# A change to a kernel

A Trainium2 kernel in raw Bass. Each change is traced through the code before it is run; then its result is given, and at the end why.

## The inputs

From the reference program:

~~~python
D_MODEL = 1024
BATCH = 1
SEQ = 1024
DEPTH = 1
HEAD = 64
RMS_EPS = 1e-6
A_WIDTH = D_MODEL
A_HEADS = A_WIDTH // HEAD
DECAY_LORA = 64
ICL_LORA = 64
GATE_LORA = 128
VRES_LORA = 32
A_COLS = 3 * A_WIDTH + DECAY_LORA + ICL_LORA + GATE_LORA
A_SPLITS = (A_WIDTH, 2 * A_WIDTH, 3 * A_WIDTH, 3 * A_WIDTH + DECAY_LORA, 3 * A_WIDTH + DECAY_LORA + ICL_LORA)
GN_EPS = 64e-5
DILATION_GROUPS = ((128, 1), (512, 4), (2048, 16))
B_HEADS_PER_GROUP = 4
B_HEADS = B_HEADS_PER_GROUP * len(DILATION_GROUPS)
B_WIDTH = B_HEADS * HEAD
B_OUT = B_HEADS_PER_GROUP * HEAD
B_COLS = 3 * B_WIDTH
DIL_BLOCK = 128
ROPE_THETA = 10000.0
C_WIDTH = D_MODEL
C_GROUPS = 8
C_CHUNK = 128
C_COLS = 2 * C_WIDTH
LN_EPS = 1e-5
N_BRANCHES = 3
GATE_COLS = N_BRANCHES * D_MODEL
IN_COLS = A_COLS + B_COLS + C_COLS + GATE_COLS
IN_SPLITS = (A_COLS, A_COLS + B_COLS, A_COLS + B_COLS + C_COLS)
N_GROUPS = 4
EXPERTS_PER_GROUP = 8
N_EXPERTS = N_GROUPS * EXPERTS_PER_GROUP
TOP_K = 2
~~~

The reference program's inputs, by name, type and shape:

~~~text
x: float32 [1, 1024, 1024]
norm_mix: float32 [1, 1024]
w_in: float32 [1, 1024, 10752]
mu_a: float32 [1, 3328]
w_decay0: float32 [1, 1024]
w_decay2: float32 [1, 64, 1024]
a0: float32 [1, 1024]
a2: float32 [1, 64, 1024]
g2: float32 [1, 128, 1024]
k_k: float32 [1, 1024]
k_a: float32 [1, 1024]
r_k: float32 [1, 16, 64]
lnx_w: float32 [1, 1024]
lnx_b: float32 [1, 1024]
vres_mu: float32 [0, 32]
vres_w1: float32 [0, 1024, 32]
vres_w2: float32 [0, 32, 1024]
vres_b: float32 [0, 1024]
sgu_ln_w: float32 [1, 1024]
sgu_ln_b: float32 [1, 1024]
sgu_ws: float32 [1, 8, 128, 128]
sgu_bs: float32 [1, 8, 128]
gate_b: float32 [1, 3, 1024]
w_pa: float32 [1, 1024, 1024]
w_pb: float32 [1, 256, 1024]
w_pc: float32 [1, 1024, 1024]
w_out: float32 [1, 1024, 1024]
norm_ffn: float32 [1, 1024]
router_grp: float32 [1, 1024, 4]
router_grp_b: float32 [1, 4]
router_exp: float32 [1, 1024, 32]
router_exp_b: float32 [1, 32]
moe_w1: float32 [1, 32, 1024, 512]
moe_w3: float32 [1, 32, 1024, 512]
moe_w2: float32 [1, 32, 512, 1024]
norm_final: float32 [1024]
~~~

## The kernel

This version passes the check below. Parts that the changes do not touch are left out, as marked.

~~~python
from contextlib import ExitStack
import concourse.bass as bass
from concourse import mybir
import numpy as np
F32 = mybir.dt.float32
I32 = mybir.dt.int32
U32 = mybir.dt.uint32
U8 = mybir.dt.uint8
ALU = mybir.AluOpType
ACT = mybir.ActivationFunctionType
AX = mybir.AxisListType
ds = bass.ds
# ... lines 13 to 20 left out
PAIRS = A_WIDTH // P
CH = 64
# ... lines 23 to 30 left out
LEAD_UNITS = 2
LAST_WINDOW = LEAD_UNITS + 2 * (PAIRS - 1)
WIDE_UNITS = (*range(LEAD_UNITS), LAST_WINDOW, SIDE_UNITS - 1)
# ... lines 34 to 148 left out
    def after(self, name, i=0):
# ... lines 150 to 260 left out
def phase_rwkv(nc, x, table_rows, w_in, w_decay2, a2, g2, cd, hT, table, ident, ya_d, z_channel, z_token, blocks_g, blocks_t, blocks_n, w0, spare_w, w0_in):
    marks = []
    with ExitStack() as ctx:
        k = Kit(nc, "rwkv", ctx, marks)
        J = NCH // 2
        NG = 2
        GJ = J // NG
        M = 2 * J
        GM = M // NG
# ... lines 270 to 282 left out
        kx, v, icl, pw, pinv, kk, sq, Y, y_out = (
            k.sb(n, [P, T]) for n in ("k", "v", "icl", "pw", "pinv", "kk", "sq", "Y", "y_out"))
        sig, Bh, Kh, cs = pinv, kk, sq, pw
# ... lines 286 to 288 left out
        G = k.sb("G", [P, M, 2, CH])
        Tt = k.sb("Tt", [P, M, CH])
        Nt = k.sb("Nt", [P, M, CH])
        Xf = k.sb("Xf", [P, GM, CH])
        ET = k.sb("ET", [P, 2, GJ, CH])
        RH = k.sb("RH", [P, 2, GJ, CH])
        LY = k.sb("LY", [P, 2, 2, GJ, CH])
        Sf = k.sb("Sf", [P, 2, CH])
# ... lines 297 to 307 left out
        scr = LY[:, :, :, :, :].rearrange("p c y j n -> p (c y j n)")
        pp = k.ps("pp", [P, 8, HALF])
# ... lines 310 to 320 left out
        side_copied = k.sem("side_copied")
        side_dve = k.sem("side_dve")
# ... lines 323 to 336 left out
        PM = sems("pe", "w a v kk rk g var gram turn Z0 X4 T4 N4 X5 N5 UT ER LY S Y")
        PA = sems("act", "k r v sig icl sq P Pinv root yroot yq TT Z0 U LY")
        PV = sems("dve", "kadd kk cs ka kf radd rk2 vadd kmax rp kn kt pl Kh rt at b bt Bh bonus G UP step nb "
                         "Xf T4 N4 N5 diag E RH S0 Sf Y vm vc Yv Yp Yn Yl Yb Yg")
# ... lines 341 to 350 left out
        def units(b):
            return pp[:, b, :].rearrange("p (m n) -> p m n", n=CH)
        def half(ap, h):
            return ap[:, h * HALF:(h + 1) * HALF]
# ... lines 355 to 367 left out
            return SIDE_WIDE if u in WIDE_UNITS else SIDE_NARROW
        def side_product(u, name):
            return SIDE_STEPS * u + side_order(u).index(name)
        def side_bank(u, name):
            if u in WIDE_UNITS:
                return {"M2": 2, "M3": 2, "M5": 4}.get(name, 7)
            return 2 if name == "M3" else 7
        def copied(u, name):
            return 4 * u + ("x", "e1", "e2", "C21").index(name) + 1
        def dve_steps(u):
            return ("S1", "S3", "S2", "S4", "C11", "F", "C22", "C12")
        def summed(u, name):
            return sum(len(dve_steps(i)) for i in range(u)) + dve_steps(u).index(name) + 1
        PAIR_ORDER = ("M2", "M1", "M6", "M7", "M4", "M5", "M3")
# ... lines 382 to 387 stand in the diff
            return 4 * p + ("x", "e1", "e2", "C21").index(name) + 1
        def pair_added(p, name):
            return 3 * p + ("C11", "C22", "C12").index(name) + 1
        def pair_corner(tile, lower):
            return wt[1 - tile][:, HK * lower:HK * lower + HK, :]
        def pair_sum(i):
            return (Tt, Tt, Nt)[i][:, M // 2 * (i % 2):M // 2 * (i % 2) + M // 2, :].rearrange("p m n -> p (m n)").rearrange("p (k n) -> p k n", k=HK)
        def stage_product(p):
            return SIDE_STEPS * (LEAD_UNITS + 2 * p) if p + 1 < PAIRS else SIDE_STEPS * (LAST_WINDOW + 1)
        def stage_unit(p, g):
            return stage_product(p) // SIDE_STEPS + g
        def raw_of(u):
            return flat[:, 0:KT * 2 * P].rearrange("p (k n) -> p k n", k=KT) if u == 1 else side_raw[:, :, :]
        def corner(u, tile, lower):
# ... lines 402 to 447 left out
        spare = G[:, :, :, :].rearrange("p m a n -> p (m a n)")
# ... lines 449 to 452 left out
        def _(sp):
# ... lines 454 to 462 left out
            for p in range(PAIRS):
# ... lines 464 to 474 left out
                sp.wait_ge(PV["G"], 4 * p + 4)
                for b in range(2 * BLOCKS):
                    rows, cols = b * GRID, b % BLOCKS * GRID
                    sp.dma_start(blocks_g[b * M:(b + 1) * M, :, :].rearrange("m s t -> s m t"),
                                 G[rows:rows + GRID, :, 0, cols:cols + GRID]).then_inc(diag_out, 16)
# ... lines 480 to 491 left out
                for src, dst in ((blocks_t, Tt), (blocks_n, Nt)):
# ... lines 493 to 503 left out
                for g in range(NG):
                    next_side(stage_unit(p, g) + 1)
# ... lines 506 to 513 left out
        def _(pe):
# ... lines 515 to 519 left out
            def across(bank, lhsT, rhs, h):
                return pe.matmul(pp[:, bank, :], lhsT, half(rhs, h), start=True, stop=True)
            for j in range(2):
                lora_down(pe, j, 1, range(KT))
            pe.wait_ge(const_in, 6 * 16)
            B11, B21, B22 = hT[:, 0:HK, 0:HALF], hT[:, HK:KT, 0:HALF], hT[:, HK:KT, HALF:T]
            def factors(u, name):
                s1, s2, s3, s4 = sums_of(u)
                return {"M1": (corner(u, 0, 0), B11), "M2": (corner(u, 0, 1), B21), "M3": (s4, B22), "M4": (corner(u, 1, 1), T4),
                        "M5": (s1, T1), "M6": (s2, T2), "M7": (s3, T3)}[name]
            def ready(u, name):
                wide = u in WIDE_UNITS
                if name == side_order(u)[0]:
                    raw_landed(pe, u)
# ... lines 534 to 540 stand in the diff
                    if u == 0:
                        pe.wait_ge(PA["icl"], 2)
                    if u == 1:
                        pe.wait_ge(side_dve, summed(0, "C12"))
                    if u == LAST_WINDOW:
                        pe.wait_ge(PV["UP"], 8 * PAIRS)
                        pe.wait_ge(PV["G"], 4 * PAIRS)
                if name == "M6":
                    pe.wait_ge(side_dve, summed(u, "S4" if wide else "C11"))
                    if wide:
                        pe.wait_ge(side_copied, copied(u, "x"))
                    if u == 0:
                        pe.wait_ge(tsums, 4)
                if name == "M5" and wide and u == 1:
                    pe.wait_ge(side_dve, summed(0, "C22"))
                if name == "M5" and not wide:
                    pe.wait_ge(side_copied, copied(u, "C21"))
                if name == "M7":
                    pe.wait_ge(side_copied, copied(u, "e1"))
                if name == "M4":
                    pe.wait_ge(side_copied, copied(u, "e2"))
                if name == "M3":
                    pe.wait_ge(side_dve, summed(u, "C11"))
# ... lines 564 to 584 left out
            def side(n):
                for _ in range(n):
                    next(sides)
            def gap(p, g, i):
                if i or g or p + 1 == PAIRS:
                    side(4)
            def paired(p, name):
# ... lines 592 to 616 left out
                if name == "M3":
                    pe.wait_ge(pair_dve, pair_added(p, "C22"))
                fresh = name in ("M2", "M1", "M5")
                for c in range(HK):
                    mm = pe.matmul(pp[:, PAIR_BANK[name], :], left[:, c, :], right[:, c, :], start=fresh and c == 0, stop=c == HK - 1,
                                   skip_group_check=True)
                mm.then_inc(pair_mm, 1)
            def lora_wa(p):
                pe.wait_ge(lw_in[0], 16 * p + 16)
                pe.wait_ge(lw_in[1], 16 * p + 16)
                for h in range(2):
                    for j, bank, name in ((0, h, "w"), (1, RATE_BANK[h], "a")):
                        rows = slice(j * CH, (j + 1) * CH)
                        pe.matmul(pp[:, bank, :], lw[rows, j, :], half(lo[rows, 0, :], h), start=True, stop=True).then_inc(PM[name], 1)
            def head_sums(banks, crossed):
                for r, c, h in ((0, 0, 0), (1, 1, 0), (0, 1, 1), (1, 0, 1)):
                    rows = slice(r * CH, (r + 1) * CH)
                    mm = pe.matmul(pp[c * CH:(c + 1) * CH, banks[h], :], one_bd[rows, rows], half(crossed[rows], h), start=True, stop=True)
# ... lines 635 to 644 stand in the diff
                    pe.wait_ge(pair_copied, pair_copy(p, "C21"))
                else:
                    pe.wait_ge(pair_dve, pair_added(p, "C12"))
                project(V_BANK[h], wt[2], h).then_inc(PM["v"], 1)
            def sum_rk(p):
                pe.wait_ge(PV["rk2"], 3 * p + 3)
                pe.wait_ge(PA["v"], 4 * p + 4)
                head_sums(V_BANK, rn).then_inc(PM["rk"], 1)
            def lora_g(p, banks=(5, 6)):
                pe.wait_ge(lw_in[2], 16 * p + 16)
                if p + 2 < PAIRS:
                    pe.wait_ge(PV["bonus"], 2 * p + 6)
                elif p + 1 < PAIRS:
                    pe.wait_ge(PV["Yg"], 2 * p)
                for h in range(2):
                    across(banks[h], lw[:, 2, :], lo[:, 1, :], h).then_inc(PM["g"], 1)
            def sum_var(p, banks=(0, 1)):
                pe.wait_ge(PA["yq"], 3 * p + 3)
                if p + 2 < PAIRS:
                    pe.wait_ge(PA["sig"], 2 * (p + 2) + 2)
                if p + 1 == PAIRS:
                    pe.wait_ge(PV["Yg"], 2 * p)
                head_sums(banks, y_out).then_inc(PM["var"], 1)
            def grams(p, jj):
# ... lines 669 to 671 left out
                if 4 * p + jj >= 2:
                    pe.wait_ge(PV["UP"], 2 * (4 * p + jj - 1))
                    pe.wait_ge(PV["G"], 4 * p + jj - 1)
                if jj == 0 and p:
                    pe.wait_ge(PV["Y"], 2 * p)
                if jj == 1:
                    pe.wait_ge(side_dve, summed(LEAD_UNITS + 2 * p - 1, "C12"))
                for j in (2 * jj, 2 * jj + 1):
                    for b, x in enumerate((icl, kx)):
                        for h, c2 in ((0, 0), (1, 1), (0, 1), (1, 0)):
                            rows, tok = slice(h * CH, (h + 1) * CH), slice((2 * j + c2) * CH, (2 * j + c2 + 1) * CH)
                            col = (j % 2) * 256 + b * P
                            out = pp[c2 * CH:(c2 + 1) * CH, 2 * (jj % 2) + h, col:col + P]
                            mm = pe.matmul(out.rearrange("p (a t) -> p a t", a=2), x[rows, tok], RA[rows, lo_i:lo_i + 2, tok],
                                           start=True, stop=True)
                mm.then_inc(PM["gram"], 1)
            def turn(p, j):
                if j == 0:
                    pe.wait_ge(PV["Kh"], p + 1)
                    pe.wait_ge(PV["Bh"], p + 1)
                    pe.wait_ge(PV["vadd"], p + 1)
                    if p:
# ... lines 694 to 701 stand in the diff
                    pe.wait_ge(PA["TT"], 8 * p + j - 1)
                for a, x in enumerate((at, Kh, v, Bh)):
                    mm = pe.transpose(pp[:, turn_bank(j), a * P:(a + 1) * P], x[:, j * P:(j + 1) * P], ident[:, :])
                mm.then_inc(PM["turn"], 1)
            def by_half(bank, m, lhsT, rhs, n=CH):
                for c2 in range(2):
                    rows = slice(c2 * CH, (c2 + 1) * CH)
                    mm = pe.matmul(bank[rows, m, 0:n], lhsT[rows], rhs[rows], start=True, stop=True)
                return mm
            def z0(p, g):
                pe.wait_ge(PV["G"], 4 * p + 4)
                pe.wait_ge(PV["vc"], p + 1)
                if g:
                    pe.wait_ge(PA["Z0"], 2 * p + 1)
                else:
                    pe.wait_ge(PV["UP"], 8 * p + 8)
                for m in range(GM):
                    mm = by_half(units(3), m, G[:, g * GM + m, 1, :], TT[:, g * GM + m, 3, :])
                mm.then_inc(PM["Z0"], 1)
            def chunks(p, g):
                n = 2 * p + g
                ms = range(g * GM, (g + 1) * GM)
                if g == 0:
# ... lines 725 to 739 stand in the diff
                pe.wait_ge(PV["Xf"], 2 * n + 1)
                if n:
                    pe.wait_ge(PV["Y"], n)
                    pe.wait_ge(PA["LY"], n)
                for m in ms:
                    mm = by_half(units(1), m % GM, Nt[:, m, :], Xf[:, m % GM, :])
# ... lines 746 to 751 stand in the diff
                gap(p, g, 1)
                pe.wait_ge(PV["T4"], n + 1)
                for m in ms:
                    mm = by_half(units(0), m % GM, G[:, m, 0, :], Tt[:, m, :])
                mm.then_inc(PM["X5"], 1)
                if g == 0 and p:
                    lora_g(p - 1)
                gap(p, g, 2)
                pe.wait_ge(PV["Xf"], 2 * n + 2)
                pe.wait_ge(PV["N4"], n + 1)
                for m in ms:
                    mm = by_half(units(2), m % GM, Xf[:, m % GM, :], Nt[:, m, :])
                mm.then_inc(PM["N5"], 1)
                gap(p, g, 3)
                pe.wait_ge(PV["N5"], n + 1)
                pe.wait_ge(PA["Z0"], 2 * p + 2)
                if n:
                    pe.wait_ge(PV["Sf"], 8 * n)
                for m in ms:
                    wide = pp[:, 3 + m % GM // 4, :].rearrange("p (m n) -> p m n", n=P)
                    mm = by_half(wide, m % 4, Nt[:, m, :], TT[:, m, 0:2, :].rearrange("p a n -> p (a n)"), P)
# ... lines 773 to 775 left out
                for j in range(g * GJ, (g + 1) * GJ):
                    for h, c2 in ((0, 0), (1, 1), (0, 1), (1, 0)):
                        m, rows = mindex(j, h), slice(c2 * CH, (c2 + 1) * CH)
                        col = (j % GJ) * P
                        mm = pe.matmul(pp[h * CH:(h + 1) * CH, c2, col:col + P].rearrange("p (a t) -> p a t", a=2),
                                       TT[rows, m, 1, :], TT[rows, m, 4:6, :], start=True, stop=True)
                mm.then_inc(PM["ER"], 1)
                for y in range(2):
                    for j in range(g * GJ, (g + 1) * GJ):
                        for step in range(2):
                            for h, c2 in ((0, 0), (1, 1), (0, 1), (1, 0)):
                                m, rows = mindex(j, h), slice(c2 * CH, (c2 + 1) * CH)
                                col = y * GJ * CH + (j % GJ) * CH
                                out = pp[h * CH:(h + 1) * CH, 2 + c2, col:col + CH]
                                if y == 0:
                                    pair = ((4, 0), (2, 3))[step]
                                else:
                                    pair = ((0, 5), (3, 6))[step]
                                mm = pe.matmul(out, TT[rows, m, pair[0], :], TT[rows, m, pair[1], :],
                                               start=step == 0, stop=step == 1)
                mm.then_inc(PM["LY"], 1)
                gap(p, g, 5)
                pe.wait_ge(PV["RH"], n + 1)
                pe.wait_ge(PA["LY"], n + 1)
                if g == 0:
                    pe.wait_ge(PV["S0"], p + 1)
                for i in range(2 * GJ):
                    c = 8 * g + i
                    j, c2 = i // 2, i % 2
                    if i or g:
# ... lines 806 to 812 stand in the diff
                        mm = pe.matmul(pp[rows, 1, c2 * 256 + j * CH:c2 * 256 + (j + 1) * CH], Sf[rows, c % 2, :], RH[rows, c2, j, :],
# ... lines 814 to 820 stand in the diff
            pe.wait_ge(lora_dve, 5)
            lora_wa(0)
            paired(0, "M7")
            for name in ("M4", "M5"):
                paired(0, name)
            side(4)
            paired(0, "M3")
            project_v(0, 0)
            sum_kk(0)
            project_v(0, 1)
            side(12)
            sum_rk(0)
            side(4 * SIDE_STEPS * LEAD_UNITS - 16)
            for p in range(PAIRS):
# ... lines 835 to 838 left out
                if p + 1 == PAIRS:
                    pe.wait_ge(PA["TT"], 8 * p + 8)
                    side(14)
                if p + 1 < PAIRS:
                    paired(p + 1, "M2")
                    paired(p + 1, "M1")
                    z0(p, 0)
                    paired(p + 1, "M6")
                    lora_wa(p + 1)
                    paired(p + 1, "M7")
                    if p:
                        sum_var(p - 1)
                    paired(p + 1, "M4")
                    paired(p + 1, "M5")
                    z0(p, 1)
                    paired(p + 1, "M3")
# ... lines 855 to 861 stand in the diff
                    side(14)
                    z0(p, 1)
                for g in range(NG):
                    chunks(p, g)
            pe.wait_ge(PV["Y"], 2 * PAIRS)
            lora_g(PAIRS - 1, (0, 3))
            side(4)
            sum_var(PAIRS - 1, (5, 6))
            side(4 * SIDE_STEPS - 4)
        @block.scalar
        def _(act):
            def pair_copy_to(p, name):
                product, dst = {"x": ("M2", half(kx, 0)), "e1": ("M6", half(kx, 1)), "e2": ("M7", half(r_of(p), 1)),
                                "C21": ("M4", half(r_of(p), 0))}[name]
# ... lines 876 to 882 left out
            for h in range(2):
                for j in range(2):
                    act.wait_ge(lora_mm, 2 * h + j + 1)
                    act.activation(half(lo[:, j, :], h), pp[:, LORA_BANK[h][j], :], ACT.Copy, scale=lom[:, j:j + 1]).then_inc(lora_act, 1)
# ... lines 887 to 891 left out
            def shifted_k(p):
                if p >= 2:
                    act.wait_ge(PV["Y"], 2 * p - 2)
                act.wait_ge(pair_dve, pair_added(p, "C12"))
                act.activation(scr[:, 1:T], kx[:, 0:T - 1], ACT.Copy, scale=column(MU_K, p)).then_inc(PA["k"], 1)
            def shifted_r(p):
                act.wait_ge(PV["kadd"], 2 * p + 2)
                act.wait_ge(pair_dve, pair_added(p, "C22"))
                act.wait_ge(pair_copied, pair_copy(p, "C21"))
                act.activation(scr[:, 1:T], r_of(p)[:, 0:T - 1], ACT.Copy, scale=column(MU_R, p)).then_inc(PA["r"], 1)
            def shifted_v(p, h):
                act.wait_ge(PV["radd"], 2 * p + 2)
                act.wait_ge(PM["v"], 2 * p + h + 1)
                act.activation(half(v, h), pp[:, V_BANK[h], :], ACT.Copy, scale=rest(MU_V, p)).then_inc(PA["v"], 1)
                n = HALF - h
                act.activation(scr[:, h * HALF + 1:h * HALF + 1 + n], pp[:, V_BANK[h], 0:n], ACT.Copy,
                               scale=column(MU_V, p)).then_inc(PA["v"], 1)
            def decay_gate(p):
# ... lines 910 to 912 left out
                for h in range(2):
                    act.wait_ge(PM["w"], 2 * p + h + 1)
                    act.activation(half(sig, h), pp[:, h, :], ACT.Sigmoid, bias=column(W0, p)).then_inc(PA["sig"], 1)
            def rate_gate(p):
                if p:
                    act.wait_ge(PM["gram"], 4 * p)
                for h in range(2):
                    act.wait_ge(PM["a"], 2 * p + h + 1)
                    act.activation(half(icl, h), pp[:, RATE_BANK[h], :], ACT.Sigmoid, bias=column(A0, p)).then_inc(PA["icl"], 1)
            def crossed_square(dst, src, scale, done):
                rows = slice(0, P)
                act.activation(half(dst, 0), half(src, 0), ACT.Square, scale=scale[rows] if scale is not None else 1.0).then_inc(done, 1)
                for r in range(2):
                    rows, other = slice(r * CH, (r + 1) * CH), slice((1 - r) * CH, (2 - r) * CH)
                    act.activation(half(dst[other], 1), half(src[rows], 1), ACT.Square,
                                   scale=scale[rows] if scale is not None else 1.0).then_inc(done, 1)
            def squares(p):
# ... lines 930 to 932 left out
                crossed_square(sq, kx, column(K_K, p), PA["sq"])
# ... lines 934 to 938 left out
            def root(p):
                act.wait_ge(PV["kmax"], 2 * p + 2)
                act.activation(sq[:, :], sq[:, :], ACT.Sqrt).then_inc(PA["root"], 1)
            def yroot(p):
                act.wait_ge(PV["Yv"], p + 1)
# ... lines 944 to 949 left out
            def side_copy(u, name, dst, stored):
# ... lines 951 to 953 left out
                act.activation(side_z[dst][:, :], pp[:, side_bank(u, name), :], ACT.Copy).then_inc(side_copied, 1)
# ... lines 955 to 963 left out
            def store_c11(u):
                act.wait_ge(side_dve, summed(u, "C11"))
                side_store(u, "x", 0, 0)
            def store_c12(u):
                act.wait_ge(side_dve, summed(u, "C12"))
                side_store(u, "e1", 0, 1)
            def store_c22(u):
                act.wait_ge(side_dve, summed(u, "C22"))
                side_store(u, "e2", 1, 1)
            def copy_c21(u):
                side_copy(u, "M4", "x", 2 * u + 1)
                act.wait_ge(side_copied, copied(u, "C21"))
# ... lines 976 to 991 left out
            def side_narrow(u, i):
                if i == 0:
                    side_copy(u, "M2", "x", 2 * u)
                    if u - 1 not in WIDE_UNITS:
                        store_c12(u - 1)
                if i == 2:
                    side_copy(u, "M6", "e1", u)
                    store_c11(u)
                if i == 3:
                    side_copy(u, "M7", "e2", u)
                if i == 4:
                    copy_c21(u)
                if i == 6:
                    store_c22(u)
# ... lines 1006 to 1009 left out
            def z0(p, g):
                act.wait_ge(PM["Z0"], 2 * p + g + 1)
                act.activation(TT[:, g * GM:(g + 1) * GM, 0, :], units(3), ACT.Copy).then_inc(PA["Z0"], 1)
            def chunks(p, g):
                n = 2 * p + g
                u = stage_unit(p, g)
                if g or p + 1 == PAIRS:
                    side_narrow(u, 0)
                for i in range(1, 4):
                    side_narrow(u, i)
                act.wait_ge(PM["UT"], n + 1)
                act.activation(TT[:, g * GM:(g + 1) * GM, 0:2, :].rearrange("p m a n -> p m (a n)"),
                               bank2(3).rearrange("p (m n) -> p m n", n=P), ACT.Copy).then_inc(PA["U"], 1)
                side_narrow(u, 4)
                act.wait_ge(PM["LY"], n + 1)
                if n:
                    act.wait_ge(PV["Y"], n)
                if g == 0 and p + 1 < PAIRS:
                    act.wait_ge(PV["vadd"], p + 2)
# ... lines 1029 to 1034 stand in the diff
            rate_gate(0)
            pair_copy_to(0, "C21")
            side_wide(0, "M1")
            shifted_k(0)
            squares(0)
            shifted_r(0)
            shifted_v(0, 0)
            root(0)
            shifted_v(0, 1)
            decays(0)
            for u in range(LEAD_UNITS):
                for name in SIDE_WIDE[u == 0:]:
                    side_wide(u, name)
            for p in range(PAIRS):
# ... lines 1049 to 1055 left out
                if p + 1 < PAIRS:
                    pair_copy_to(p + 1, "x")
                    z0(p, 0)
                    pair_copy_to(p + 1, "e1")
                    decay_gate(p + 1)
                    pair_copy_to(p + 1, "e2")
                    rate_gate(p + 1)
                    pair_copy_to(p + 1, "C21")
                    if p:
                        yroot(p - 1)
                    z0(p, 1)
                    act.wait_ge(PV["vadd"], p + 1)
                    shifted_k(p + 1)
                    squares(p + 1)
                    shifted_r(p + 1)
# ... lines 1071 to 1080 stand in the diff
                        side_wide(LAST_WINDOW, name)
                    yroot(p - 1)
                    for name in SIDE_WIDE[5:]:
                        side_wide(LAST_WINDOW, name)
                    z0(p, 1)
                for g in range(NG):
                    chunks(p, g)
            ysquare(PAIRS - 1)
            side_wide(SIDE_UNITS - 1, "M1")
            yroot(PAIRS - 1)
            for name in SIDE_WIDE[1:]:
                side_wide(SIDE_UNITS - 1, name)
        @block.gpsimd
        def _(pool):
# ... lines 1095 to 1108 left out
            for p in range(PAIRS):
# ... lines 1110 to 1116 left out
                for x in (Tt, Nt):
                    pool.memset(x[:, :, :], 0.0).then_inc(blank, 1)
        @block.vector
        def _(dve):
# ... lines 1121 to 1134 left out
            def pair_add(p, name):
                product, copy, dst = {"C11": ("M1", "x", half(kx, 0)), "C22": ("M5", "e2", half(r_of(p), 1)),
                                      "C12": ("M3", "e1", half(kx, 1))}[name]
# ... lines 1138 to 1147 left out
            def side_step(ins, u, name):
                done[0] += 1
                assert summed(u, name) == done[0], (u, name)
                ins.then_inc(side_dve, 1)
            def side_sums(u, names=("S1", "S3", "S2", "S4")):
# ... lines 1153 to 1157 left out
                for name in names:
                    if name == "S1":
                        side_step(dve.tensor_tensor(s1, corner(u, 1, 0), corner(u, 1, 1), ALU.add), u, "S1")
                        dve.wait_ge(side_dve, summed(u, "S1"))
                    if name == "S3":
                        side_step(dve.tensor_tensor(s3, corner(u, 0, 0), corner(u, 1, 0), ALU.subtract), u, "S3")
                    if name == "S2":
                        side_step(dve.tensor_tensor(s2, s1, corner(u, 0, 0), ALU.subtract), u, "S2")
                        dve.wait_ge(side_dve, summed(u, "S2"))
                    if name == "S4":
                        side_step(dve.tensor_tensor(s4, corner(u, 0, 1), s2, ALU.subtract), u, "S4")
            def side_add(u, name):
                dst, product, after = {"C11": ("x", "M1" if u not in WIDE_UNITS else "M2", "x"), "F": ("e1", "M5", "e1"),
                                       "C22": ("e2", "M5", "e2"), "C12": ("e1", "M3", "e1")}[name]
                dve.wait_ge(side_mm, side_product(u, product) + 1)
                dve.wait_ge(side_copied, copied(u, after))
                if name == "C12":
                    dve.wait_ge(side_dve, summed(u, "F"))
# ... lines 1176 to 1180 left out
            def decay_sums(p):
                dve.wait_ge(PA["sig"], 2 * p + 2)
# ... lines 1183 to 1187 left out
                dve.tensor_tensor_scan(cs[:, :], running[:, :], sig[:, :], 0.0, ALU.mult, ALU.add).then_inc(PV["cs"], 1)
            def rates(p):
                dve.wait_ge(PA["icl"], 2 * p + 2)
# ... lines 1191 to 1193 left out
                dve.tensor_scalar(rn[:, :], icl[:, :], column(K_A, p), rest(K_A, p), ALU.mult, ALU.add).then_inc(PV["ka"], 1)
            def mix_shift(name, mark, dst, col, p):
                dve.wait_ge(PA[name], p + 1)
                dve.tensor_scalar(dst[:, 0:1], dst[:, 0:1], rest(col, p), None, ALU.mult).then_inc(PV[mark], 1)
                dve.scalar_tensor_tensor(out=dst[:, 1:T], in0=dst[:, 1:T], scalar=rest(col, p), in1=scr[:, 1:T],
                                         op0=ALU.mult, op1=ALU.add).then_inc(PV[mark], 1)
            def keys(p):
                mix_shift("k", "kadd", kx, MU_K, p)
                dve.wait_ge(PV["kadd"], 2 * p + 2)
                if p:
                    dve.wait_ge(PM["turn"], 8 * p)
                dve.tensor_scalar(kk[:, :], kx[:, :], column(K_K, p), None, ALU.mult).then_inc(PV["kk"], 1)
                dve.wait_ge(PV["ka"], p + 1)
                dve.wait_ge(PA["sq"], 3 * p + 3)
                dve.tensor_tensor(kx[:, :], kx[:, :], rn[:, :], ALU.mult).then_inc(PV["kf"], 1)
            def receive(p):
                mix_shift("r", "radd", r_of(p), MU_R, p)
# ... lines 1211 to 1217 stand in the diff
                for rows, to, h in ((slice(0, P), slice(0, P), 0), (slice(0, CH), slice(CH, P), 1), (slice(CH, P), slice(0, CH), 1)):
                    dve.scalar_tensor_tensor(out=half(rn[to], h), in0=half(r_of(p)[rows], h), scalar=column(R_K, p)[rows],
                                             in1=half(kx[rows], h), op0=ALU.mult, op1=ALU.mult).then_inc(PV["rk2"], 1)
            def inverse_norms(p):
                dve.wait_ge(PA["root"], p + 1)
                dve.reciprocal(sq[:, :], sq[:, :]).then_inc(PV["rp"], 1)
            def scaled(p):
                dve.wait_ge(PV["vadd"], p + 1)
                dve.wait_ge(PM["rk"], p + 1)
                for h in range(2):
                    if p >= 2:
                        dve.wait_ge(PV["Yb"], p - 1)
                    dve.tensor_tensor(half(bonus[p % 2], h), pp[:, V_BANK[h], :], half(v, h), ALU.mult).then_inc(PV["bonus"], 1)
                yield
                last = chunked(pw[:, :])[:, :, CH - 1:CH].to_broadcast([P, NCH, CH])
                dve.wait_ge(PV["rp"], p + 1)
                dve.tensor_tensor(kk[:, :], kk[:, :], sq[:, :], ALU.mult).then_inc(PV["kn"], 1)
# ... lines 1235 to 1246 left out
                dve.scalar_tensor_tensor(out=chunked(at)[:, :, 1:CH], in0=chunked(kk[:, :])[:, :, 1:CH], scalar=-1.0,
                                         in1=chunked(pw[:, :])[:, :, 0:CH - 1], op0=ALU.mult,
                                         op1=ALU.mult).then_inc(PV["at"], 1)
                dve.tensor_scalar(chunked(at)[:, :, 0:1], chunked(kk[:, :])[:, :, 0:1], -1.0, None,
                                  ALU.mult).then_inc(PV["at"], 1)
                yield
                dve.tensor_tensor(icl[:, :], kk[:, :], icl[:, :], ALU.mult).then_inc(PV["b"], 1)
                yield
                dve.wait_ge(PV["b"], p + 1)
                dve.tensor_tensor(icl[:, :], icl[:, :], pinv[:, :], ALU.mult).then_inc(PV["bt"], 1)
# ... lines 1257 to 1259 left out
                dve.tensor_tensor(chunked(Bh[:, :]), chunked(icl[:, :]), last, ALU.mult).then_inc(PV["Bh"], 1)
            def masks(p, jj):
                n = 4 * p + jj
                dve.wait_ge(PM["gram"], n + 1)
                if jj == 0 and p:
# ... lines 1265 to 1267 left out
                    dve.wait_ge(PM["LY"], 2 * p)
# ... lines 1269 to 1272 left out
                ms = slice(4 * jj, 4 * jj + 4)
                strict8 = strict.unsqueeze(1).unsqueeze(1).to_broadcast([P, 4, 2, CH])
                upto8 = upto.unsqueeze(1).to_broadcast([P, 4, CH])
                dve.tensor_tensor(G[:, ms, :, :], both[:, 1 - r_i, :, :, :], strict8, ALU.mult).then_inc(PV["G"], 1)
                for b in range(2):
                    dve.tensor_tensor(TT[:, ms, 5 + b, :], both[:, r_i, :, b, :], upto8, ALU.mult).then_inc(PV["UP"], 1)
# ... lines 1279 to 1303 left out
            def variance(p):
                dve.wait_ge(PM["var"], p + 1)
                dve.tensor_scalar(y_out[:, :], bank2(0 if p + 1 < PAIRS else 5), 1.0 / HEAD, GN_EPS, ALU.mult, ALU.add).then_inc(PV["Yv"], 1)
# ... lines 1307 to 1314 left out
            def gated(p):
# ... lines 1316 to 1319 left out
                for h in range(2):
                    dve.wait_ge(PM["g"], 2 * p + h + 1)
                    dve.tensor_tensor(half(y_out, h), half(Y, h), pp[:, 5 + h if p + 1 < PAIRS else 3 * h, :], ALU.mult).then_inc(PV["Yg"], 1)
# ... lines 1323 to 1339 left out
            def chunks(p, g, other):
                n = 2 * p + g
                u = stage_unit(p, g)
                ms = slice(g * GM, (g + 1) * GM)
# ... lines 1344 to 1346 left out
                dve.wait_ge(PM["X4"], n + 1)
                if n:
                    dve.wait_ge(PM["N5"], n)
                dve.tensor_tensor(Xf[:, :, :], units(0), over(lfold[:, 0, :], GM), ALU.mult).then_inc(PV["Xf"], 1)
# ... lines 1351 to 1354 left out
                dve.tensor_tensor(Tt[:, ms, :], Tt[:, ms, :], units(1), ALU.add).then_inc(PV["T4"], 1)
                dve.wait_ge(PM["N4"], n + 1)
                dve.tensor_tensor(Nt[:, ms, :], Nt[:, ms, :], units(2), ALU.add).then_inc(PV["N4"], 1)
# ... lines 1358 to 1360 left out
                dve.tensor_tensor(Xf[:, :, :], units(0), over(lfold[:, 1, :], GM), ALU.mult).then_inc(PV["Xf"], 1)
# ... lines 1362 to 1364 left out
                dve.tensor_tensor(Nt[:, ms, :], Nt[:, ms, :], units(2), ALU.add).then_inc(PV["N5"], 1)
# ... lines 1366 to 1368 left out
                ends = plast[p % 2][:, 8 * g:8 * g + 8].rearrange("p (j c) -> p c j", c=2).unsqueeze(3).to_broadcast([P, 2, GJ, CH])
                dve.wait_ge(PV["pl"], p + 1)
                dve.tensor_tensor(ET[:, :, :, :], fold.unsqueeze(1).unsqueeze(1).to_broadcast([P, 2, GJ, CH]), ends,
                                  ALU.mult).then_inc(PV["diag"], 1)
                between(1 + g)
                dve.wait_ge(PM["ER"], n + 1)
                dve.wait_ge(PV["diag"], n + 1)
                both = pp[:, 0:2, :].rearrange("p c (j a n) -> p c j a n", j=GJ, a=2)
                dve.tensor_tensor(ET[:, :, :, :], ET[:, :, :, :], both[:, :, :, 0, :], ALU.add).then_inc(PV["E"], 1)
                toks = r_of(p)[:, g * HALF:(g + 1) * HALF].rearrange("p (j c t) -> p c j t", j=GJ, c=2)
                dve.tensor_tensor(RH[:, :, :, :], both[:, :, :, 1, :], toks, ALU.add).then_inc(PV["RH"], 1)
                if g == 0:
                    dve.memset(Sf[:, 0, :], 0.0).then_inc(PV["S0"], 1)
                dve.wait_ge(PA["LY"], n + 1)
                for i in range(2 * GJ):
# ... lines 1384 to 1390 stand in the diff
                dve.wait_ge(PM["Y"], n + 1)
                if g == 0 and p:
                    dve.wait_ge(PV["Yb"], p)
                    dve.wait_ge(PV["Yg"], 2 * p)
                out = Y[:, g * HALF:(g + 1) * HALF].rearrange("p (j c t) -> p c j t", j=GJ, c=2)
                dve.tensor_tensor(out, pp[:, 1, :].rearrange("p (c j t) -> p c j t", c=2, j=GJ), LY[:, :, 1, :, :],
                                  ALU.add).then_inc(PV["Y"], 1)
                side_add(u, "C12")
            side_sums(0)
            decay_sums(0)
            rates(0)
            pair_add(0, "C22")
            pair_add(0, "C12")
            keys(0)
# ... lines 1405 to 1415 left out
            side_add(0, "C22")
            next(steps)
            side_add(0, "C12")
# ... lines 1419 to 1421 left out
            for name in ("C11", "F", "C22", "C12"):
                side_add(1, name)
            for p in range(PAIRS):
# ... lines 1425 to 1429 left out
                side_sums(LEAD_UNITS + 2 * p)
                if p + 1 < PAIRS:
# ... lines 1432 to 1437 left out
                    pair_add(p + 1, "C22")
                    pair_add(p + 1, "C12")
# ... lines 1440 to 1445 left out
                else:
# ... lines 1447 to 1451 left out
                    side_add(LAST_WINDOW, "C22")
                    side_add(LAST_WINDOW, "C12")
# ... lines 1454 to 1466 left out
            side_add(SIDE_UNITS - 1, "C22")
            side_add(SIDE_UNITS - 1, "C12")
# ... lines 1469 to 1471 left out
QKV_LAST_READ = {"M1": "M1", "M2": "C11", "M5": "C22", "M6": "E1", "M3": "C12", "M7": "E2", "M4": "C21"}
QKV_BANKS = 6
def phase_qkv(nc, w_in, w_pc, w0, w0_in, z_u, z_v, ws, bs, ln_w, ln_b, cd, hT, ident, QK, VS, yC, y_extra, rows):
    with ExitStack() as ctx:
# ... lines 1476 to 1490 left out
        pp = k.ps("pp", [P, 8, HALF])
# ... lines 1492 to 1542 left out
        def _(dve):
# ... lines 1544 to 1614 left out
            for q in range(UNITS_QK):
# ... lines 1616 to 1632 left out
                op(dve.tensor_tensor(QK[:, b, columns(1)], QK[:, b, columns(0)], bank(q, "M5"), ALU.add), f"C22{q}")
                after(f"F{q}")
                op(dve.tensor_tensor(QK[:, a, columns(1)], QK[:, a, columns(1)], bank(q, "M3"), ALU.add), f"C12{q}")
                after(f"C22{q}")
# ... lines 1637 to 1648 left out
        def _(sp):
# ... lines 1650 to 1670 left out
            for q in range(UNITS_QK):
                sp.wait_ge(sums, marks[f"C12{q}"])
# ... lines 1673 to 1677 left out
                elif q + 2 == UNITS_QK:
# ... lines 1679 to 1818 left out
def phase_attend(nc, cd, scratch, z_gate, w_pc, ya_d, QK, VS, ident, table, yA, yB, yC, mT, w_pa, w_pb, wp0, wp0_in, w0_in):
    with ExitStack() as ctx:
# ... lines 1821 to 1838 left out
        pp = k.ps("pp", [P, 8, HALF])
# ... lines 1840 to 1848 left out
        S = k.sem("scores")
        PT = k.sem("turned")
        PV = k.sem("weighted")
# ... lines 1852 to 1921 left out
        def _(pe):
            def quarters():
                for n in range(2 * KT):
                    kt, h = n // 2, n % 2
                    for quarter in range(4):
                        if quarter == 0:
                            if h == 0 and kt:
                                pe.wait_ge(wp_in[kt % 2], 16 * ((kt + 1) // 2))
                            elif h == 0:
# ... lines 1931 to 1943 left out
            for r in range(ROUNDS):
                for u, n, group, j, windows, blk in pair(r):
# ... lines 1946 to 1948 left out
                    for pr in range(2):
                        for wi, kk in enumerate(keys(group, j, pr, windows, blk)):
                            for hf in range(2):
                                rows = slice(hf * HEAD, (hf + 1) * HEAD)
                                mm = pe.matmul(score_tile(u, 2 * pr + hf, wi), q[u][rows, pr, :],
                                               kk[rows].rearrange("p a r l -> p (a r l)"), start=True, stop=True)
# ... lines 1955 to 2087 left out
LAST_READ = {"M1": "C11", "M5": "C22", "M2": "C11", "M6": "E1", "M3": "C12", "M7": "E2", "PB0": "multPB0", "PB1": "multPB1", "M4": "C21",
             "PB2": "multPB2", "PB3": "multPB3"}
def phase_merge(nc, z_gates, w_pa, w_pb, yA, yB, table, mT, w_out, wo, wo_in, wp0, wp0_in, spare):
    with ExitStack() as ctx:
# ... lines 2092 to 2100 left out
        pp = k.ps("pp", [P, 8, HALF])
# ... lines 2102 to 2120 left out
        def _(dve):
# ... lines 2122 to 2167 left out
            for q in range(Q):
# ... lines 2169 to 2188 left out
                op(dve.tensor_tensor(m1[u], e3[u], bank(q, "M5"), ALU.add), f"C22{q}")
                after(f"F{q}")
                op(dve.tensor_tensor(e1[u], e1[u], bank(q, "M3"), ALU.add), f"C12{q}")
                after(f"C22{q}")
                gated(m1[u], b, 1, 0, f"C22{q}")
                after(f"C12{q}")
                gated(e1[u], a, 1, 0, f"C12{q}")
# ... lines 2196 to 2285 left out
def phase_out(nc, x, wr_g, wr_e, rb_g, rb_e, norm_ffn, cd, mT, wo, wo_in, free, ident, x2_d, h2_d, nf,
              slot_u, wts, unit_i, extra_i, tok_u, moe):
    with ExitStack() as ctx:
# ... lines 2289 to 2328 left out
        pp = k.ps("pp", [P, 8, HALF])
# ... lines 2330 to 2354 left out
        def wide(ap, shape):
            return ap.to_broadcast(shape)
        @block.vector
        def _(dve):
# ... lines 2359 to 2365 left out
            def choose(t):
# ... lines 2367 to 2373 left out
                link(dve.tensor_tensor(em[:, t, :].rearrange("p (g e) -> p g e", g=4),
                                       LG[:, t, 8:40].rearrange("p (g e) -> p g e", g=4),
                                       wide(goh[:, t, :].unsqueeze(2), [P, 4, 8]), ALU.add))
# ... lines 2377 to 2428 left out
            link(dve.tensor_tensor(cnt[:, :, :], wide(exc[:, :].unsqueeze(2), [P, E, 8]),
                                   wide(cst["thresholds"][:, :].unsqueeze(1), [P, E, 8]), ALU.is_gt))
# ... lines 2431 to 2438 left out
            link(dve.tensor_tensor(ov[:, :, :], pos, wide(cap[:, :].unsqueeze(1), [P, NT, E]), ALU.is_ge))
            link(dve.tensor_tensor(ov[:, :, :], ov[:, :, :], wide(over[:, 3:4, :], [P, NT, E]), ALU.mult))
            link(dve.tensor_tensor(sl[:, :, :], pos, wide(base[:, :].unsqueeze(1), [P, NT, E]), ALU.add))
            link(dve.tensor_tensor(sl[:, :, :], sl[:, :, :], ov[:, :, :], ALU.add))
            link(dve.scalar_tensor_tensor(out=ov[:, :, :], in0=pos, scalar=float(SLOTS), in1=wide(shift[:, :].unsqueeze(1), [P, NT, E]),
# ... lines 2444 to 2451 left out
            link(dve.tensor_tensor(flat_ramp, wide(slots.unsqueeze(2), shape), wide(cst["block_start"][:, :].unsqueeze(1), shape), ALU.is_ge), "ramp")
# ... lines 2453 to 2458 left out
            link(dve.tensor_tensor(ex[:, :, 0:4], LG[:, :, 0:4], wide(g8[:, :, 0:1], [P, NT, 4]), ALU.subtract))
# ... lines 2460 to 2599 left out
def phase_experts(nc, moe, w_d, h2_d, y_d, x2_d, x2, nf, ident, tok_u, unit_i, extra_i, slot_u, wts, norm_final, out, spare):
    with ExitStack() as ctx:
# ... lines 2602 to 2610 left out
        pp = k.ps("pp", [P, 8, HALF])
# ... lines 2612 to 2616 left out
        silu_s, copied = (k.sem(n) for n in ("silu_s", "copied"))
# ... lines 2618 to 2624 left out
        M = k.steps("more_pe", ["turn", "w1", "w3", "w2"])
# ... lines 2626 to 2628 left out
        nf_in, spread, summed, added, squares, mean, roots, rstd, scaled, stored = (
            k.sem(f"last_{n}") for n in ("nf_in", "spread", "summed", "added", "squares", "mean", "roots", "rstd", "scaled", "stored"))
# ... lines 2631 to 2716 left out
        def _(pe):
# ... lines 2718 to 2741 left out
            def lower(n):
                landed(pe, "w2", n)
                pe.wait_ge(hidT_s, n + 1)
                if n:
                    pe.wait_ge(copied, n)
# ... lines 2747 to 2775 left out
            pe.wait_ge(copied, N)
# ... lines 2777 to 2804 left out
            for i, t in enumerate(PE_TILES):
# ... lines 2806 to 2810 left out
                mm.then_inc(summed, 1)
        @block.scalar
        def _(act):
            for n in range(N + 1):
# ... lines 2815 to 2819 left out
                if n:
# ... lines 2821 to 2824 left out
                    act.activation(yo[u][:, :], bank2(6), ACT.Copy).then_inc(copied, 1)
                    act.wait_ge(copied, m + 1)
# ... lines 2827 to 2841 left out
            for t in range(NT):
                if t in PE_TILES:
                    act.wait_ge(summed, PE_TILES.index(t) + 1)
# ... lines 2845 to 3006 left out
~~~

## The check

Each version is built for the chip and then run in the instruction-level simulator with its race detector on. The run must end, and the outputs must be finite and agree with the reference within bounds. A version can fail by a data race, a semaphore race, a deadlock, NaN or inf, wrong values, a read of memory that it has not written, or a refusal by the build. The simulator fills memory that was never written with NaN and refuses most reads of bytes that still belong to an earlier tile.

## Change 1, to the kernel above

~~~diff
--- before.py
+++ after.py
@@ -382,6 +382,10 @@
         PAIR_BANK = {"M2": 5, "M5": 5, "M3": 5, "M1": 6, "M6": 6, "M7": 6, "M4": 6}
         V_BANK = (6, 5)
         RATE_BANK = (2, 4)
+        def key_bank(p):
+            return RATE_BANK if p else (0, 1)
+        def early(p, g):
+            return g == 1 and p + 2 < PAIRS
         def pair_product(p, name):
             return len(PAIR_ORDER) * p + PAIR_ORDER.index(name) + 1
         def pair_copy(p, name):
@@ -534,7 +538,7 @@
                     if u and u - 1 in WIDE_UNITS:
                         pe.wait_ge(side_copied, copied(u - 1, "C21"))
                     elif u:
-                        pe.wait_ge(side_dve, summed(u - 1, "C12"))
+                        pe.wait_ge(side_dve, summed(u - 1, "C22"))
                 if name == "M1" and not wide:
                     pe.wait_ge(side_copied, copied(u, "x"))
                 if name == "M2" and wide:
@@ -635,10 +639,8 @@
                 return mm
             def sum_kk(p):
                 pe.wait_ge(PA["sq"], 3 * p + 3)
-                pe.wait_ge(PA["sig"], 2 * p + 2)
-                if p >= 2:
-                    pe.wait_ge(PV["Yv"], p - 1)
-                head_sums((0, 1), sq).then_inc(PM["kk"], 1)
+                pe.wait_ge(PA["icl" if p else "sig"], 2 * p + 2)
+                head_sums(key_bank(p), sq).then_inc(PM["kk"], 1)
             def project_v(p, h):
                 pe.wait_ge(wt_in[2], 16 * p + 16)
                 if h == 0:
@@ -694,8 +696,10 @@
                         pe.wait_ge(PV["Sf"], NCH * p)
                 if p + j == 0:
                     pe.wait_ge(side_dve, summed(LEAD_UNITS - 1, "C22"))
-                if j == 1 and p:
-                    pe.wait_ge(side_dve, summed(LEAD_UNITS + 2 * p - 1, "C12"))
+                if j == 1 and p and early(p - 1, 1):
+                    pe.wait_ge(side_copied, copied(LEAD_UNITS + 2 * p, "x"))
+                elif j == 1 and p:
+                    pe.wait_ge(side_dve, summed(LEAD_UNITS + 2 * p - 1, "C22"))
                 elif j == 1:
                     pe.wait_ge(side_copied, copied(LEAD_UNITS - 1, "C21"))
                 if j >= 2:
@@ -725,15 +729,12 @@
                     pe.wait_ge(inv_in, 16 * 4 * BLOCKS * (p + 1))
                     pe.wait_ge(PV["UP"], 8 * p + 8)
                     if p + 1 < PAIRS:
-                        pe.wait_ge(PV["kmax"], 2 * p + 4)
-                        pe.wait_ge(PA["icl"], 2 * p + 4)
-                    else:
+                        pe.wait_ge(PA["sig"], 2 * p + 4)
+                    if p:
                         pe.wait_ge(PV["Yv"], p)
-                else:
-                    pe.wait_ge(PV["Sf"], 8 * n)
-                for m in ms:
-                    mm = by_half(units(0), m % GM, G[:, m, 0, :], Tt[:, m, :])
-                mm.then_inc(PM["X4"], 1)
+                    for m in ms:
+                        mm = by_half(units(0), m % GM, G[:, m, 0, :], Tt[:, m, :])
+                    mm.then_inc(PM["X4"], 1)
                 if g == 0 and p + 1 < PAIRS:
                     sum_rk(p + 1)
                 gap(p, g, 0)
@@ -746,6 +747,10 @@
                 mm.then_inc(PM["T4"], 1)
                 if p + 1 == PAIRS and g == 0:
                     pe.wait_ge(side_dve, summed(LAST_WINDOW, "C12"))
+                if p + 1 < PAIRS and g == 0:
+                    pe.wait_ge(PV["kmax"], 2 * p + 4)
+                if g:
+                    pe.wait_ge(side_dve, summed(stage_unit(p, 0), "C12"))
                 for m in ms:
                     mm = by_half(units(2), m % GM, Xf[:, m % GM, :], Nt[:, m, :])
                 mm.then_inc(PM["N4"], 1)
@@ -806,7 +811,7 @@
                         pe.wait_ge(PV["Sf"], NCH * p + c)
                     for h in range(2):
                         rows = slice(h * CH, (h + 1) * CH)
-                        mm = pe.matmul(pp[rows, 4 if c2 == 0 else 0, 0:CH], ET[rows, c2, j, :], Sf[rows, c % 2, :], start=True, stop=True)
+                        mm = pe.matmul(pp[rows, 4, c2 * CH:(c2 + 1) * CH], ET[rows, c2, j, :], Sf[rows, c % 2, :], start=True, stop=True)
                     mm.then_inc(PM["S"], 1)
                     for h in range(2):
                         rows = slice(h * CH, (h + 1) * CH)
@@ -814,7 +819,12 @@
                                        start=True, stop=True)
                     if i + 1 == 2 * GJ:
                         mm.then_inc(PM["Y"], 1)
-                    side((i + 1) // 2 - i // 2)
+                    if g == 0 and i % 2 == 0:
+                        for m in (GM + i, GM + i + 1):
+                            mm = by_half(units(0), m % GM, G[:, m, 0, :], Tt[:, m, :])
+                        if i + 2 == 2 * GJ:
+                            mm.then_inc(PM["X4"], 1)
+                    side(1 if early(p, g) or i % 2 else 0)
             for name in ("M2", "M1", "M6"):
                 paired(0, name)
             pe.wait_ge(lora_act, 6)
@@ -855,7 +865,8 @@
                     project_v(p + 1, 0)
                     sum_kk(p + 1)
                     project_v(p + 1, 1)
-                    side(4)
+                    if p == 0:
+                        side(4)
                 else:
                     z0(p, 0)
                     sum_var(p - 1)
@@ -1029,6 +1040,8 @@
                 act.activation(LY[:, :, :, :, :].rearrange("p c y j n -> p (c y j n)"), bank2(2), ACT.Copy).then_inc(PA["LY"], 1)
                 side_narrow(u, 5)
                 side_narrow(u, 6)
+                if early(p, g):
+                    side_narrow(u + 1, 0)
             pair_copy_to(0, "e1")
             decay_gate(0)
             pair_copy_to(0, "e2")
@@ -1071,10 +1084,11 @@
                     act.wait_ge(PM["turn"], 8 * p + 8)
                     act.wait_ge(PV["bonus"], 2 * p + 2)
                     shifted_v(p + 1, 0)
+                    shifted_v(p + 1, 1)
                     root(p + 1)
-                    shifted_v(p + 1, 1)
                     decays(p + 1)
-                    side_narrow(stage_unit(p, 0), 0)
+                    if p == 0:
+                        side_narrow(stage_unit(p, 0), 0)
                 else:
                     z0(p, 0)
                     for name in SIDE_WIDE[3:5]:
@@ -1211,7 +1225,7 @@
             def norms(p):
                 dve.wait_ge(PM["kk"], p + 1)
                 for h in range(2):
-                    dve.tensor_scalar(half(sq, h), pp[:, h, :], 1e-24, None, ALU.max).then_inc(PV["kmax"], 1)
+                    dve.tensor_scalar(half(sq, h), pp[:, key_bank(p)[h], :], 1e-24, None, ALU.max).then_inc(PV["kmax"], 1)
             def bonus_weights(p):
                 dve.wait_ge(PV["radd"], 2 * p + 2)
                 dve.wait_ge(PV["kf"], p + 1)
@@ -1384,7 +1398,7 @@
                     c = 8 * g + i
                     j, c2 = i // 2, i % 2
                     dve.wait_ge(PM["S"], NCH * p + c + 1)
-                    dve.tensor_tensor(Sf[:, (c + 1) % 2, :], pp[:, 4 if c2 == 0 else 0, 0:CH], LY[:, c2, 0, j, :],
+                    dve.tensor_tensor(Sf[:, (c + 1) % 2, :], pp[:, 4, c2 * CH:(c2 + 1) * CH], LY[:, c2, 0, j, :],
                                       ALU.add).then_inc(PV["Sf"], 1)
                     if i in (1, 3):
                         side_add(u, "F" if i == 1 else "C22")
~~~

### Trace

1. Hunks in order.
 - `key_bank`, `early`: key sums move to banks (2,4) for p>=1; a flag marks g=1, p<=5 (PAIRS=8).
 - `ready`: the first product of a unit after a narrow unit waits C22(u-1), no longer C12(u-1).
 - `sum_kk`: banks change; the wait becomes `icl` for p>=1; the Yv wait goes.
 - `turn` j==1: waits the x copy, or C22.
 - PE `chunks` head: X4 is issued only for g=0; waits become sig and Yv; the Sf wait goes.
 - N4: gains waits on kmax (g=0) and C12 (g=1).
 - S: all in bank 4, columns c2*64.
 - Loop: X4 of g=1 goes in at even i; `side` is called on every i when early.
 - `side(4)` and the matching ACT copy stay for p==0 only; ACT adds `side_narrow(u + 1, 0)`.
 - ACT `shifted_v(p+1,1)` moves before `root`; DVE `norms` and Sf read the new banks.

2. Do the side products still count up? A product is 4 steps and a unit has 7 products. Early loops run 8 steps: M3 of u at i=0..3, M2 of u+1 at i=4..7. That replaces `side(4)` for p=1..6, exactly the successors of p=0..5. `u + 1` equals `stage_unit(p+1,0)`: 3+2p+1 = 2+2(p+1). ACT's early copy fires for the same p. The counts agree.

3. Can early M2 deadlock? At i=4 the PE issues S, then waits C22(u). DVE performs C22 at `i in (1, 3)`, after Sf of i=3 and before it waits for S of i=4. M5 and the e2 copy come earlier. That wait resolves. M2 also waits `raw_landed`; the load comes from `next_side(stage_unit(p, g) + 1)` in the same SP iteration, whose inner waits are left out. ACT then waits C12(u), which DVE does after Y. No cycle is visible.

4. Is X4 for g=1 safe in bank 0? Its ER readers E and RH finish before `pe.wait_ge(PV["RH"], n + 1)`, and S no longer uses bank 0. GM=8: i=0,2,4,6 covers offsets 0..7. The increment at i=6 gives X4=2p+2, as DVE expects with `n + 1`. The Tt data came under the whole-pair `inv_in` wait at g=0. `mm` is reassigned only at even i, while Y increments at i=7. Closed.

5. Do both S halves collide in bank 4? S(c) waits Sf 16p+c, so DVE has finished reading S(c-1). UT of the next chunk waits `PV["Sf"], 8 * n`. T4 keeps its Y and LY waits, so dropping Sf at the g=1 head leaves bank 1 covered.

6. Key sums in banks 2 and 4: `PA["icl"]` 2p+2 says ACT has read both banks of `lora_wa`. Readers are `norms` on the same `key_bank(p)`. The next bank-2 writer in that pair is N4 at g=0, which waits kmax 2p+4; UT, writing bank 4, follows it. X4 waits sig 2p+4 and Yv p for banks 0 and 1. The kmax count for pair p+1 ends at 2(p+1)+2 = 2p+4. Covered.

7. Turn: the p=0 waits (C22 of wide unit 1, in bank 4; C21, in bank 7) indicate turn banks 4 and 7, though the definition is left out. For p=1..6 bank 7 last held M2 of unit 2+2p, and the wait is its x copy. For p=7 it held M5 of unit 15, and the wait is C22(15). M1 later restarts bank 7 after Z0 and icl waits that follow the TT copies on ACT. This holds.

8. The old C12(u-1) wait also protected bank 2, because narrow M3 writes there (`return 2 if name == "M3" else 7`) and C12 reads it. Who replaces it at every boundary?
 - g=0 to g=1: N4's new `summed(stage_unit(p, 0), "C12")`.
 - g=1 to the next pair: `grams` jj==1 waits `summed(LEAD_UNITS + 2 * p - 1, "C12")`, for p=1..7. Unit 16's M2 also waits UP and G after those grams.
 - Last pair to the final unit: units 17 and 18 run in chunks(7,0) and chunks(7,1); the final wide unit SIDE_UNITS-1, taken as 19, follows. No new wait is added here.

9. Follow that last boundary. PE after the loop: `pe.wait_ge(PV["Y"], 2 * PAIRS)`, lora_g into banks 0 and 3, `side(4)`, sum_var into 5 and 6, then `side(4 * SIDE_STEPS - 4)`. DVE increments Y and only then runs `side_add(u, "C12")`, reading unit 18's M3 in bank 2. So the Y wait does not cover it. M1(19) now waits only C22(18). M2(19), wide, writes bank 2; its listed conditions are for u==0, u==1 and u==LAST_WINDOW, so none applies to 19.

10. Does something else order it? sum_var waits yq 24 and Yg 14. Yg 14 precedes C12(18) on DVE. ysquare's printed place is before ACT's final-unit M1 copy; its waits are left out, but squaring Y reads only Y. M6 wide waits S4(19), which comes after C12(18) in DVE's counted order, so the question is whether M2 precedes M6 in SIDE_WIDE, whose definition is left out. The special waits on M2 (C12(0) for u==1, UP and G for LAST_WINDOW) would be redundant after M6, because S4 already follows them; that points to M2 before M6. Against it, M5's C22(0) wait for u==1 is also redundant if M5 follows M6, as its s1 operand requires. The evidence leans to M2 second.

11. If M2 is early, PE writes bank 2 while DVE may read it, on the same partitions. The Trainium skill's PSUM page says such a pair of engines on one bank and quadrant must be kept apart by semaphores, since the hardware does not arbitrate. Elapsed time through ysquare is no ordering.

12. ACT reorder: `shifted_v(p+1,1)` waits PM v, and `project_v(p+1,1)` follows sum_kk on PE without needing `root`. No cycle.

13. Weighing: indices, counts and the main loop close. The open place is bank 2 at the final unit, where C12(18) lost its wait and only an unseen order could restore it. The forecast is a PSUM race there, with a pass the alternative if M6 comes first.

Verdict before the run: it fails with a data race (chance of passing: 40 in 100).

### Result

The version failed with a data race.

~~~text
PsumBankConflict: PSUM bank conflict (core 0): PE WRITE(rwkv_pp) and the earlier DVE READ(rwkv_pp) both use PSUM bank 2, partitions 0-31, and nothing orders them: the earlier instruction is DVE instruction #1125 and engine PE is only synchronized with DVE instructions through #1124.
Prior Instruction I-11183 : DVE TensorTensor wait:S[rwkv_side_dve]>=150 out=[dt.float32@rwkv_side_ze1_set:[[512, 128], [1, 512]]] in=[dt.float32@rwkv_side_ze1_set:[[512, 128], [1, 512]], dt.float32@rwkv_pp_set+1024:[[4096, 128], [1, 512]]] op=AluOpType.add  update:S[rwkv_side_dve]++1
Current Instruction I-7529 :  PE Matmult out=[dt.float32@rwkv_pp_set+1024:[[4096, 128], [1, 512]]] in=[dt.float32@mix_hT_set+4096:[[8192, 128], [1, 512]], dt.float32@rwkv_side_raw_set+1024:[[2048, 128], [1, 128]]] start_tensor_calc=True stop_tensor_calc=False tile_size=(128, 128) tile_position=(0, 0) 
~~~

## Trying a fix

Steps 9 to 11 found it: `side_dve>=150` is F of unit 18 (8 * 18 + 6), so DVE #1125 is C12(18); the PE matmul is M2(19), reading `B21`. A repair must order M2(19) after C12(18); the one tried does so at `M2` itself, leaving M1(19) early.

~~~diff
--- before.py
+++ after.py
@@ -547,4 +547,6 @@
                     if u == 1:
                         pe.wait_ge(side_dve, summed(0, "C12"))
+                    if u + 1 == SIDE_UNITS:
+                        pe.wait_ge(side_dve, summed(u - 1, "C12"))
                     if u == LAST_WINDOW:
                         pe.wait_ge(PV["UP"], 8 * PAIRS)
~~~

The new wait is for 152, which C12(18) supplies. M3(18) is issued in the last chunk loop and DVE adds it right after Y, needing nothing of unit 19, so no deadlock follows. Bank 2 elsewhere has the waits of step 8, and bank 4 is free once Y reaches 16. The remaining risk is a later fault in left-out lines that the first message hid; a pass is likely. Chance of passing: 88 in 100.

The patched version passed the check.

The pass bears out that C12(18) against M2(19) was the open pair; the patched version was not run on a chip. The patch cures the fault and keeps every hunk of the change. M1(19) still starts after C22(18); what it gives up is the overlap of M2(19) with C12(18), which both need bank 2. The C12 wait could also stand at the first product of unit 19 in `ready`, at the cost of holding M1(19) too.

## Why change 1 failed

The rule that decides the case is that two engines' accesses to one PSUM bank and quadrant need an order; it comes from the Trainium skill's PSUM page. Before the change, the C12 wait on a unit's first product in `ready` stood ahead of M2 and protected it.

A chip has the same hazard: an overlap raises `PSUM_COLLISION`, and M2 landing before the read would replace M3. Whether timing would overlap them was not run.

The trace in hindsight. Steps 9 to 11 decided it, and the run stopped at the pair they name. One cover in step 7 is misplaced for p=7: the Z0 and icl waits do not describe it, and `pe.wait_ge(PA["TT"], 8 * p + 8)` directly before `side(14)` covers the restart of bank 7 by M1(16). Recounted: 17 and 18 are the last pair's units, and yq 24, Yg 14, kmax 2p+4, C22(15) for p=7 and eight side steps in an early loop all hold.

Step 10 rested on the left-out `SIDE_WIDE` and inferred M2 before M6. The result settles that: after M6's S4(19) wait, M2 would have been ordered behind C12(18). Step 7 inferred the turn banks from waits, their definition being left out, and step 3 left SP's inner waits open; the patched version, which keeps those lines, ran without a deadlock or a race there. The trace named no second fault, and the patched version showed none.

To carry over. When a wait at the start of each work unit is weakened and its lost cover is put back at chosen sites, list every boundary, including the last unit outside the loop, and check each later write to the bank the dropped wait protected, using the bank map of that unit's kind.
